# A change to a kernel

A Trainium2 kernel in raw Bass. Each change is traced through the code before it is run; then its result is given, and at the end why.

## The inputs

From the reference program:

~~~python
D_MODEL = 1024
BATCH = 1
SEQ = 256
DEPTH = 2
GRID_W = 64
CTX_LEN = 256
NORM_EPS = 1e-6
A_HEADS = 4
A_DK = 128
A_DV = 128
A_CONV = 5
A_CHUNK = 64
B_HEADS = 8
B_Q_RANK = 384
B_KV_RANK = 256
B_NOPE = 64
B_ROPE = 32
B_DV = 64
B_QBLOCK = 128
ROPE_THETA = 10000.0
C_HEADS = 16
C_DH = D_MODEL // C_HEADS
WIN_R = 8
WIN_C = 16
D_FF = 2816
N_EXPERTS = 8
TOP_K = 2
D_FF_EXPERT = 3584
N_EVEN = (DEPTH + 1) // 2
N_ODD = DEPTH // 2
IN_SPLITS = (A_HEADS * A_DK, A_HEADS * A_DK, A_HEADS * A_DV, A_HEADS * A_DV, 2 * A_HEADS, 2 * A_HEADS, B_Q_RANK, B_KV_RANK, B_ROPE)
IN_DIM = sum(IN_SPLITS)
MIX_OUT = A_HEADS * A_DV + B_HEADS * B_DV
kernel_name = 'hybrid_gdn_mla_nat_moe_dit'
F32 = jnp.float32
_drawn_inputs = setup_inputs
def setup_inputs(seed: int = 0) -> dict:
    key = jax.random.key(seed)
    ks = iter(list(jax.random.split(key, 40)))
    D = D_MODEL
    nrm = lambda shape, scale: jax.random.normal(next(ks), shape, F32) * scale
    gain = lambda shape: 1.0 + 0.02 * jax.random.normal(next(ks), shape, F32)
    dt = jnp.exp(jax.random.uniform(next(ks), (N_EVEN, 2, A_HEADS), F32, math.log(1e-3), math.log(1e-1)))
    return {
        'x': nrm((BATCH, SEQ, D), 1.0),
        'c': nrm((BATCH, D), 1.0),
        'ctx': nrm((BATCH, CTX_LEN, D), 1.0),
        'c_ctx': nrm((D,), 1.0),
        'ada_w': nrm((DEPTH, D, 6 * D), 0.5 * D ** -0.5),
        'ada_b': nrm((DEPTH, 6 * D), 0.01),
        'norm_g': gain((DEPTH, 2, D)),
        'ev_w_in': nrm((N_EVEN, D, IN_DIM), D ** -0.5),
        'ev_conv_w': nrm((N_EVEN, A_CONV, 2 * A_HEADS * A_DK + A_HEADS * A_DV), A_CONV ** -0.5),
        'ev_a_log': jnp.log(jax.random.uniform(next(ks), (N_EVEN, 2, A_HEADS), F32, 1.0, 16.0)),
        'ev_dt_bias': dt + jnp.log(-jnp.expm1(-dt)),
        'ev_gdn_norm_g': gain((N_EVEN, A_DV)),
        'ev_q_norm_g': gain((N_EVEN, B_Q_RANK)),
        'ev_w_uq': nrm((N_EVEN, B_Q_RANK, B_HEADS * (B_NOPE + B_ROPE)), B_Q_RANK ** -0.5),
        'ev_kv_norm_g': gain((N_EVEN, B_KV_RANK)),
        'ev_w_ukv': nrm((N_EVEN, B_KV_RANK, B_HEADS * (B_NOPE + B_DV)), B_KV_RANK ** -0.5),
        'ev_w_out': nrm((N_EVEN, MIX_OUT, D), MIX_OUT ** -0.5),
        'ev_ffn_wg': nrm((N_EVEN, D, D_FF), D ** -0.5),
        'ev_ffn_wu': nrm((N_EVEN, D, D_FF), D ** -0.5),
        'ev_ffn_wd': nrm((N_EVEN, D_FF, D), D_FF ** -0.5),
        'od_w_qkv': nrm((N_ODD, D, 3 * D), D ** -0.5),
        'od_rpb': nrm((N_ODD, C_HEADS, 2 * WIN_R - 1, 2 * WIN_C - 1), 0.1),
        'od_w_out': nrm((N_ODD, D, D), D ** -0.5),
        'od_router': nrm((N_ODD, D, N_EXPERTS), D ** -0.5),
        'od_exp_wg': nrm((N_ODD, N_EXPERTS, D, D_FF_EXPERT), D ** -0.5),
        'od_exp_wu': nrm((N_ODD, N_EXPERTS, D, D_FF_EXPERT), D ** -0.5),
        'od_exp_wd': nrm((N_ODD, N_EXPERTS, D_FF_EXPERT, D), D_FF_EXPERT ** -0.5),
        'final_norm_g': gain((D,)),
    }
def setup_inputs(seed=0):
    import zlib
    import numpy as np
    out = dict(_drawn_inputs(seed))
    spreads = {}
    factors = {'ev_a_log': 2.788,
     'ev_gdn_norm_g': 38.884,
     'ev_q_norm_g': 8.0,
     'ev_kv_norm_g': 8.0,
     'od_rpb': 45.304,
     'final_norm_g': 10.055}
    for name, (base, spread) in spreads.items():
        noise = np.random.default_rng([zlib.crc32(name.encode()), seed]).standard_normal(out[name].shape)
        drawn = base * np.exp(spread * noise) if base else spread * noise
        out[name] = __import__('jax').numpy.asarray(drawn.astype(out[name].dtype))
    for name, factor in factors.items():
        out[name] = (out[name] * factor).astype(out[name].dtype)
    return out
~~~

## The kernel

This version passes the check below. Parts that the changes do not touch are left out, as marked.

~~~python
import math
from contextlib import ExitStack
import concourse.bass as bass
import numpy as np
from concourse import mybir
P = 128
D = 1024
KB = D // P
L = 256
NT = 2 * L // P
T = 2 * L
EPS = 1e-6
# ... lines 13 to 18 left out
GRID_W, WIN_C, WIN_R = 64, 16, 8
# ... lines 20 to 22 left out
E, FFE = 8, 3584
# ... lines 24 to 33 left out
IDENT, UP, LO, SLO, SUP, LEV5, LEV6, ROT, IOTA, SMALL = range(10)
N_CONST = 10
R_C, R_NG, R_CONV, R_QG, R_KVG = 0, 16, 48, 108, 111
WAVES = E + 3
# ... lines 38 to 46 left out
def constants():
# ... lines 48 to 71 left out
    col = GRID_W - 1 - i % GRID_W
# ... lines 73 to 76 left out
def build(nc, A, out):
    f32, i32, f32r = mybir.dt.float32, mybir.dt.int32, mybir.dt.float32r
    ALU, ACT, AX = mybir.AluOpType, mybir.ActivationFunctionType, mybir.AxisListType
    ctx = ExitStack()
    with ctx:
# ... lines 82 to 94 left out
        X = sb("X", [P, NT, D])
        ZS = sb("ZS", [P, NT, 512], parts=[(0, NT * 512)])
        YB = sb("YB", [P, 4, T], parts=[(0, 4 * T)])
        CM = sb("CM", [P, N_CONST, P])
# ... lines 99 to 108 left out
        ONE = sb("ONE", [P, P])
# ... lines 110 to 118 left out
        SELM = sb("SELM", [P, 2, E])
        WR = sb("WR", [P, 2, WAVES + 1])
        WG = sb("WG", [P, 2, WAVES + 1])
        RF = sb("RF", [P, 4])
        RI = sb("RI", [P, 4], i32)
        RFB = sb("RFB", [P, WAVES])
        RIB = sb("RIB", [P, WAVES], i32)
# ... lines 126 to 157 left out
        RTMP = HB[:, 2560:3072].rearrange("p (a t) -> p a t", a=2)
# ... lines 159 to 196 left out
        SELT = ZS[:, 1, 0:2 * P].rearrange("p (a b) -> p a b", a=2)
# ... lines 198 to 213 left out
        PS = ctx.enter_context(nc.psum_tensor("PS", [P, 8, 512], f32))
# ... lines 215 to 393 left out
        rt_mm, rt_ev, rk_mm, rt_tab = (sem(n) for n in ("router_mm", "router_step", "rank_mm", "wave_tables"))
        SHIFT_MM, LOGITS_MM, TURNED_MM = 1, 2, 3
        WEIGHTS_EV, LOGITS_EV, GAP_EV, CHOICE_EV, KINDS_EV = 1, 2, 3, 4, 5
        e_sel, e_gmm, e_gev, e_tr, e_trev = (sem(n) for n in ("sel_ready", "gather_mm", "gathered", "sel_transposed",
                                                             "sel_t_ready"))
        e_grp, e_silu, e_h, e_htr, e_htev, e_y, e_sc, e_add, e_zero = (sem(n) for n in (
# ... lines 400 to 408 left out
        def _(sp):
# ... lines 410 to 415 left out
            def load_constants():
                sp.dma_start(CM[:, 1:, :].rearrange("p a b -> p (a b)"), A["masks"][:, P:]).then_inc(s_const, 16)
# ... lines 418 to 489 left out
            sp.wait_ge(rt_tab, 2)
            waves = sp.value_load(RI[0:1, 0:1], min_val=E, max_val=WAVES)
# ... lines 492 to 495 left out
            for t in range(2):
                sp.wait_ge(fin_ok, t + 1)
                sp.dma_start(out[0, t * P:t * P + P, :], X[:, t, :]).then_inc(s_out, 16)
            sp.wait_ge(s_out, 32)
        @block.gpsimd
        def _(pool):
            def seq(ins, count=[0]):
                count[0] += 1
                ins.then_inc(pool_seq, 1)
                pool.wait_ge(pool_seq, count[0])
            pool.memset(ROWSB[:, :], 0.0).then_inc(rows_zero, 1)
            pool.memset(ST[:, :, :], 0.0).then_inc(rows_zero, 1)
            pool.memset(ONE[:, :], 1.0).then_inc(done["pool"], 1)
# ... lines 509 to 527 left out
            pool.nop().then_inc(done["pool"], 1)
# ... lines 529 to 536 left out
            pool.nop().then_inc(x_ok, 1)
# ... lines 538 to 545 left out
            pool.nop().then_inc(done["pool"], 1)
# ... lines 547 to 554 left out
            pool.nop().then_inc(done["pool"], 1)
# ... lines 556 to 592 left out
            pool.nop().then_inc(done["pool"], 1)
# ... lines 594 to 597 left out
            def window(i):
# ... lines 599 to 601 left out
                pool.tensor_tensor(v, v, m, ALU.add).then_inc(bias_ok, 1)
# ... lines 603 to 607 left out
            pool.nop().then_inc(done["pool"], 1)
        @block.scalar
        def _(act):
            def seq(ins, count=[0]):
                count[0] += 1
                ins.then_inc(act_seq, 1)
                act.wait_ge(act_seq, count[0])
# ... lines 615 to 622 left out
            act.dma_start(CM[:, IDENT, :], A["masks"][:, IDENT * P:IDENT * P + P]).then_inc(s_ident, 16)
# ... lines 624 to 634 left out
            act.dma_start(X[:, 0:2, :], A["x"][0].rearrange("(t p) n -> p t n", p=P)).then_inc(s_x, 16)
            act.dma_start(X[:, 2:4, :], A["ctx"][0].rearrange("(t p) n -> p t n", p=P)).then_inc(s_x, 16)
# ... lines 637 to 653 left out
            def norm(stage, n, nt0, xn, nxt=None):
                begin(act, "act", stage)
                act.wait_ge(norm_rstd, ("norm0", "norm1", "norm2").index(stage) + 1)
                for i in range(n):
                    if i >= 2:
                        act.wait_ge(norm_tr, nt0 + i - 1)
                    act.activation(xn(i), X[:, i, :], ACT.Copy, scale=SS[:, 16 + i:17 + i]).then_inc(xn_ready, 1)
# ... lines 661 to 669 left out
                act.nop().then_inc(done["act"], 1)
            begin(act, "act", "norm0")
            act.wait_ge(norm_rstd, 1)
            for i in range(NT):
                if i >= 2:
                    act.wait_ge(norm_tr, i - 1)
                act.activation(XN[:, i % 2, :], X[:, i, :], ACT.Copy, scale=SS[:, 16 + i:17 + i]).then_inc(xn_ready, 1)
# ... lines 677 to 681 left out
            act.nop().then_inc(done["act"], 1)
# ... lines 683 to 719 left out
            act.activation(GB8[:, :, 0, :], GB8[:, :, 0, :], ACT.Ln, bias=ONE[:, 0:1]).then_inc(sp_ln, 1)
# ... lines 721 to 725 left out
            act.activation(SS[:, 0:16], PS[:, 7, 0:16], ACT.Sqrt, bias=EPSC[:, 1:2], scale=float(DK)).then_inc(l2_sd, 1)
            act.activation(SS[:, 16:32], PS[:, 7, 16:32], ACT.Sqrt, bias=EPSC[:, 0:1]).then_inc(l2_sd, 1)
            act.wait_ge(tok_z, NT)
            act.nop().then_inc(done["act"], 1)
            act.wait_ge(l2_sd, 2)
            act.nop().then_inc(done["act"], 1)
# ... lines 732 to 750 left out
            act.nop().then_inc(done["act"], 1)
# ... lines 752 to 762 left out
            act.nop().then_inc(done["act"], 1)
            def attention(pairs, base, pm, pt, depth, scale):
# ... lines 765 to 786 left out
                act.nop().then_inc(done["act"], 1)
# ... lines 788 to 793 left out
            def expand(s):
                for d in dirs:
# ... lines 796 to 798 left out
                    for q in range(4):
                        r = slice(32 * q, 32 * q + 32)
# ... lines 801 to 803 left out
            act.nop().then_inc(done["act"], 1)
# ... lines 805 to 813 left out
            for s in range(NT):
                level_ready(6, s)
                for d in dirs:
                    t = TILE_OF[d][s]
                    act.wait_ge(g_kqS, pair(1, d, s))
                    for h in range(4):
                        hs = slice(h * DK, h * DK + DK)
# ... lines 821 to 839 left out
            act.nop().then_inc(done["act"], 1)
# ... lines 841 to 854 left out
            for t in range(NT):
                tile = slice(t * P, t * P + P)
# ... lines 857 to 861 left out
            act.nop().then_inc(done["act"], 1)
# ... lines 863 to 874 left out
            act.nop().then_inc(done["act"], 1)
# ... lines 876 to 895 left out
            act.nop().then_inc(done["act"], 1)
# ... lines 897 to 901 left out
            act.nop().then_inc(done["act"], 1)
# ... lines 903 to 914 left out
            act.nop().then_inc(done["act"], 1)
# ... lines 916 to 924 left out
            def square(i):
                act.wait_ge(out_ev, 2 * NT + 2 + i + 1)
                seq(act.activation(QB[:, 0:D], X[:, i, :], ACT.Square, accum_out=SS[:, i:i + 1]))
# ... lines 928 to 938 left out
            for i in range(2):
                act.activation(X[:, 2 + i, :], X[:, i, :], ACT.Copy, scale=SS[:, 16 + i:17 + i]).then_inc(xn_ready, 1)
            act.wait_ge(gb_ready, 4)
            act.wait_ge(xn_ready, 14)
            act.wait_ge(rt_ev, GAP_EV)
            act.activation(RTB[:, 80:82], RTB[:, 82:84], ACT.Exp).then_inc(rt_e, 1)
# ... lines 945 to 954 stand in the diff
                        act.wait_ge(e_h, NGR * w + s - 1)
                    act.activation(SE[0:64, s % 2, :], PS[64:P, 2 + s % 2, 0:GROUP], ACT.Silu)
                    act.activation(SE[64:P, s % 2, :], PS[0:64, s % 2, 0:GROUP], ACT.Silu).then_inc(e_silu, 1)
                def hidden_columns(p):
                    act.wait_ge(e_htr, NPAIR * w + p + 1)
                    act.activation(HET[:, 7 * p:7 * p + 7, :].rearrange("p a b -> p (a b)"),
# ... lines 961 to 967 stand in the diff
                    if p:
                        hidden_columns(p - 1)
# ... lines 970 to 976 stand in the diff
                        last = act.activation(YE[r0:r0 + 64, 0, 512 * n:512 * n + 512],
                                              PS[64 * n:64 * n + 64, bank, :], ACT.Copy)
                    return last
# ... lines 980 to 985 stand in the diff
                act.wait_ge(fin_x, i + 1)
                seq(act.activation(QB[:, 0:D], X[:, i, :], ACT.Square, accum_out=SS[:, i:i + 1]))
# ... lines 988 to 990 left out
        def _(dve):
            def seq(ins, count=[0]):
                count[0] += 1
                ins.then_inc(dve_seq, 1)
                dve.wait_ge(dve_seq, count[0])
            def end(ins):
                ins.then_inc(done["dve"], 1)
# ... lines 998 to 1003 left out
            dve.nop().then_inc(done["dve"], 1)
            def ada_rows(l, g):
                dve.wait_ge(ada_mm, 12 * l + 4 * g + 4)
                dve.tensor_tensor(MOD[:, g, :], PS[:, 4 + g, :], BADD[:, g, :], ALU.add).then_inc(mod_rows, 1)
# ... lines 1008 to 1011 left out
            def ada_norm(l, which):
                sh, sc = ((0, 0), (0, 2)) if which == 0 else ((1, 2), (2, 0))
                ng = SM[:, R_NG + (2 * l + which) * KB:R_NG + (2 * l + which + 1) * KB]
                for r in range(2):
                    for c in range(2):
                        to = slice(4 * c, 4 * c + 4)
                        dve.scalar_tensor_tensor(AB[:, which, r, 0, to], MT[:, sc[0], :, sc[1] + c, r], 1.0,
                                                 ng[:, to], ALU.add, ALU.mult)
                        last = dve.tensor_copy(AB[:, which, r, 1, to], MT[:, sh[0], :, sh[1] + c, r])
                return last
            def x_low(i, nt0, high):
                tile = slice(i * P, i * P + P)
# ... lines 1024 to 1029 left out
            def norm(stage, n, nt0, l, which, dst, high=None):
# ... lines 1031 to 1034 left out
                for i in range(n):
                    dve.wait_ge(norm_tr, nt0 + i + 1)
                    for k in range(KB):
                        r = i // 2
                        last = dve.tensor_scalar(dst[:, k, i * P:i * P + P],
                                                 PS[:, 2 * (i % 2) + k // 4, (k % 4) * P:(k % 4) * P + P],
                                                 AB[:, which, r, 0, k:k + 1], AB[:, which, r, 1, k:k + 1],
                                                 ALU.mult, ALU.add)
# ... lines 1043 to 1048 left out
                dve.nop().then_inc(done["dve"], 1)
# ... lines 1050 to 1066 left out
            def modulate(k):
                for r in range(2):
                    v = hT[:, k, r * L:r * L + L]
                    last = dve.tensor_scalar(v, v, AB[:, 0, r, 0, k:k + 1], AB[:, 0, r, 1, k:k + 1], ALU.mult, ALU.add)
# ... lines 1071 to 1080 left out
            dve.nop().then_inc(done["dve"], 1)
            begin(dve, "dve", "win")
            dve.memset(CIN, 0.0).then_inc(cin_zero, 1)
            for b in range(12):
# ... lines 1085 to 1088 left out
                for j in range(TAPS):
# ... lines 1090 to 1093 left out
                    else:
                        ins = dve.scalar_tensor_tensor(acc, of, w, acc, ALU.mult, ALU.add)
                        if j < TAPS - 1:
                            seq(ins)
                ins.then_inc(conv_done, 1)
            dve.wait_ge(conv_done, 12)
            dve.nop().then_inc(done["dve"], 1)
            begin(dve, "dve", "tok")
            for j in range(NT, 3 * NT):
# ... lines 1103 to 1106 left out
                if j == 2 * NT - 1:
# ... lines 1108 to 1110 left out
                    dve.tensor_tensor(GB8[:, :, 2, :], P2[:, :, 0:8], dt, ALU.add).then_inc(sp_in, 1)
# ... lines 1112 to 1120 left out
            seq(dve.scalar_tensor_tensor(GB8[:, :, 2, :], GB8[:, :, 2, :], 0.0, GB8[:, :, 0, :], ALU.max, ALU.add))
# ... lines 1122 to 1127 left out
            dve.nop().then_inc(done["dve"], 1)
# ... lines 1129 to 1152 left out
            dve.nop().then_inc(done["dve"], 1)
# ... lines 1154 to 1169 left out
            for j in range(H_B + 1):
# ... lines 1171 to 1174 left out
                ins = dve.tensor_tensor(v, v, RTMP[rs, j % 2, :], ALU.add)
                ins.then_inc(rot_ev, 1)
# ... lines 1177 to 1182 left out
            dve.nop().then_inc(done["dve"], 1)
            def attention(pairs, base, pm, add_bias, out_of, scale):
# ... lines 1185 to 1212 left out
                dve.nop().then_inc(done["dve"], 1)
# ... lines 1214 to 1221 left out
            dve.nop().then_inc(done["dve"], 1)
            begin(dve, "dve", "gdn")
            def expand(s):
                for d in dirs:
# ... lines 1226 to 1228 left out
                    for q in range(4):
                        r = slice(32 * q, 32 * q + 32)
# ... lines 1231 to 1243 left out
            for s in range(NT):
                for d in dirs:
# ... lines 1246 to 1249 left out
                    for h in range(4):
                        v = VBETA[:, h, :] if d == 0 else VTOK[:, t, h * DK:h * DK + DK]
                        last = dve.scalar_tensor_tensor(DIR[d]["R"][:, h, :], PS[:, 4 * d, h * DK:h * DK + DK],
                                                        NBE[:, d, t, h:h + 1], v, ALU.mult, ALU.add)
# ... lines 1254 to 1260 left out
                for d in dirs:
                    b, t = DIR[d], TILE_OF[d][s]
                    dve.wait_ge(g_o, both(d, s + 1))
                    for h in range(4):
                        last = dve.scalar_tensor_tensor(b["S"][:, h, :], b["S"][:, h, :], EG[:, d, 2, t, h:h + 1],
                                                        PS[:, 4 * d, h * DK:h * DK + DK], ALU.mult, ALU.add)
                    last.then_inc(g_So, 1)
                    dve.wait_ge(g_qe, both(d, s + 1))
                    dve.tensor_tensor(OD[:, d, t, :], OD[:, d, t, :], PS[:, 4 * d + 1, :], ALU.add).then_inc(g_So, 1)
# ... lines 1270 to 1273 left out
            dve.nop().then_inc(done["dve"], 1)
            begin(dve, "dve", "gout")
            for t in range(NT):
                dve.tensor_tensor(OD[:, 0, t, :], OD[:, 0, t, :], OD[:, 1, t, :], ALU.add).then_inc(go_sum, 1)
            dve.wait_ge(go_sd, 1)
            seq(dve.reciprocal(SS[:, 32:48], SS[:, 16:32]))
            for t in range(NT):
                for h in range(4):
                    hs = slice(h * DK, h * DK + DK)
# ... lines 1283 to 1291 left out
            dve.nop().then_inc(done["dve"], 1)
            def add_out(stage, base, nt):
                dve.wait_ge(gb_ready, 1 if stage == "out0" else 3)
                for i in range(2 * nt):
                    n, t = i // nt, i % nt
                    cols = slice(512 * n, 512 * n + 512)
                    dve.wait_ge(out_mm, base + i + 1)
                    seq(dve.tensor_tensor(ZS[:, i % 2, :], PS[:, i % 4, :], GB[:, t // 2, cols], ALU.mult))
                    dve.tensor_tensor(X[:, t, cols], X[:, t, cols], ZS[:, i % 2, :], ALU.add).then_inc(out_ev, 1)
# ... lines 1301 to 1303 left out
            dve.nop().then_inc(done["dve"], 1)
# ... lines 1305 to 1326 left out
            for n in range(2):
                for t in range(NT):
                    dve.wait_ge(down_mm, NDOWN + NT * n + t)
                    cols = slice(512 * n, 512 * n + 512)
                    seq(dve.tensor_tensor(ZS[:, t % 2, :], PS[:, 4 * n + t, :], GB[:, t // 2, cols], ALU.mult))
                    dve.tensor_tensor(X[:, t, cols], X[:, t, cols], ZS[:, t % 2, :], ALU.add).then_inc(down_ev, 1)
            dve.wait_ge(down_ev, 2 * NT)
            dve.nop().then_inc(done["dve"], 1)
# ... lines 1335 to 1341 left out
            dve.nop().then_inc(done["dve"], 1)
            begin(dve, "dve", "natt")
            def add_bias(i, v):
                dve.wait_ge(bias_ok, i + 1)
                seq(dve.scalar_tensor_tensor(v[:, :, 0:L], BM[:, i % NBIAS, :, :], float(DH) ** 0.5, v[:, :, 0:L],
                                             ALU.mult, ALU.add))
            attention(N_PAIRS, NM, PC, add_bias, lambda h, t: turned(OC[:, h, t * P:t * P + P]), DH ** -0.5)
            begin(dve, "dve", "out1")
            rc = RTB[:, 256:320].rearrange("p (e k) -> p e k", e=E)
            rw = RW[:, :, :].rearrange("p k e -> p e k")
            def modulation(i):
                return AB[:, 1, 0, i, :].rearrange("p (a k) -> p a k", a=1).to_broadcast([P, E, KB])
            seq(dve.tensor_tensor(rc, rw, modulation(1), ALU.mult))
            seq(dve.tensor_reduce(RTB[:, 320:328], rc, AX.X, ALU.add))
# ... lines 1356 to 1362 stand in the diff
            dve.reciprocal(SS[:, 16:18], SS[:, 8:10]).then_inc(norm_rstd, 1)
            def r8(at, n=2):
                return RTB[:, at:at + 8 * n].rearrange("p (t e) -> p t e", t=n)
# ... lines 1366 to 1370 left out
            dve.tensor_copy(LGT, PS[0:E, 0, 0:L]).then_inc(rt_ev, 1)
            seq(dve.tensor_scalar(PRIO, CM[:, IOTA, 0:8], -1.0, 8.0, ALU.mult, ALU.add))
            def pick(mx, pk):
                seq(dve.tensor_reduce(mx, LG, AX.X, ALU.max))
                for t in range(2):
                    seq(dve.scalar_tensor_tensor(TMP[:, t, :], LG[:, t, :], mx[:, t:t + 1], PRIO, ALU.is_equal, ALU.mult))
                seq(dve.tensor_reduce(RTB[:, 88:90], TMP, AX.X, ALU.max))
                for t in range(2):
                    seq(dve.tensor_scalar(pk[:, t, :], TMP[:, t, :], RTB[:, 88 + t:89 + t], None, ALU.is_equal))
            dve.wait_ge(rt_mm, TURNED_MM)
            dve.wait_ge(norm_rstd, 4)
            for t in range(2):
                last = dve.scalar_tensor_tensor(LG[:, t, :], PS[:, 1, 8 * t:8 * t + 8], SS[:, 16 + t:17 + t], RCON,
                                                ALU.mult, ALU.add)
            seq(last)
            pick(M1, PK1)
            seq(dve.scalar_tensor_tensor(LG, PK1, -3e38, LG, ALU.mult, ALU.add))
            pick(M2, PK2)
            dve.tensor_tensor(RTB[:, 82:84], M2, M1, ALU.subtract).then_inc(rt_ev, 1)
            seq(dve.tensor_tensor(SELM[:, :, :], PK1, PK2, ALU.add))
            dve.nop().then_inc(rt_ev, 1)
            def select(col, kind):
                for t in range(2):
                    if kind == 0:
                        last = dve.tensor_scalar(SEL[:, t, :], CM[:, IOTA, :], WR[:, t, col], None, ALU.is_equal)
                    else:
                        last = dve.tensor_scalar(SEL[:, 2 + t, :], CM[:, IOTA, :], WR[:, t, col], WG[:, t, col],
                                                 ALU.is_equal, ALU.mult)
                last.then_inc(e_sel, 1)
            def take_rows(n):
                for half in range(2):
                    dve.wait_ge(e_gmm, 2 * n + half + 1)
                    for k in range(4 * half, 4 * half + 4):
                        last = dve.tensor_scalar(XG[:, k, :], PS[:, half, (k % 4) * P:(k % 4) * P + P],
                                                 AB[:, 1, 0, 0, k:k + 1], AB[:, 1, 0, 1, k:k + 1], ALU.mult, ALU.add)
                    last.then_inc(e_gev, 1)
            dve.wait_ge(rk_mm, 1)
            RK = WR[:, :, 0:E]
            for t in range(2):
                last = dve.scalar_tensor_tensor(RK[:, t, :], PS[:, 2, 8 * t:8 * t + 8], 1.0, SELM[:, t, :], ALU.add,
                                                ALU.mult)
            seq(last)
# ... lines 1413 to 1419 stand in the diff
            G1, G2 = RTB[:, 90:92], RTB[:, 92:94]
            seq(dve.tensor_scalar(G1, RTB[:, 80:82], 1.0, None, ALU.add))
            take_rows(0)
            dve.wait_ge(rt_mm, LOGITS_MM)
            dve.memset(ACC, 0.0).then_inc(e_add, 4)
# ... lines 1425 to 1429 left out
            WT = WG[:, :, 0:E]
            for t in range(2):
                last = dve.tensor_scalar(TMP[:, t, :], PK1[:, t, :], G1[:, t:t + 1], None, ALU.mult)
            seq(last)
            for t in range(2):
                last = dve.scalar_tensor_tensor(WT[:, t, :], PK2[:, t, :], G2[:, t:t + 1], TMP[:, t, :], ALU.mult, ALU.add)
# ... lines 1436 to 1449 stand in the diff
            def each(v):
# ... lines 1451 to 1487 stand in the diff
                        dve.wait_ge(e_htr, NPAIR * w + s // 2 - 1)
                    to = HE[s // 2 % 2][:, GROUP * (s % 2):GROUP * (s % 2) + GROUP]
                    dve.tensor_tensor(to[64:P, :], SE[0:64, s % 2, :], PS[0:64, 2 + s % 2, 0:GROUP], ALU.mult)
                    dve.tensor_tensor(to[0:64, :], SE[64:P, s % 2, :], PS[64:P, s % 2, 0:GROUP],
                                      ALU.mult).then_inc(e_h, 1)
# ... lines 1493 to 1501 stand in the diff
            seq(last)
            for i in range(4):
                cols = slice(512 * (i % 2), 512 * (i % 2) + 512)
                dve.wait_ge(e_sc, 4 * waves + i + 1)
                seq(dve.tensor_tensor(ACC[:, i // 2, cols], PS[:, SCB[i], :], GE[:, cols], ALU.mult))
                last = dve.tensor_tensor(X[:, i // 2, cols], X[:, i // 2, cols], ACC[:, i // 2, cols], ALU.add)
# ... lines 1508 to 1511 left out
            for t in range(2):
                dve.wait_ge(fin_sd, t + 1)
                seq(dve.reciprocal(SS[:, 16 + t:17 + t], SS[:, 8 + t:9 + t]))
                dve.scalar_tensor_tensor(X[:, t, :], X[:, t, :], SS[:, 16 + t:17 + t], FG, ALU.mult,
                                         ALU.mult).then_inc(fin_ok, 1)
        @block.tensor
        def _(pe):
            mm = pe.matmul
            def end():
                pe.nop().then_inc(done["pe"], 1)
            def ident(n=P):
                return CM[0:n, IDENT, 0:n]
# ... lines 1524 to 1528 left out
            def ada_products(l, i):
                g, q = i // 4, i % 4
                w = wait_chunk(pe, first[f"ada{l}_{i}"])
                for k in range(2):
                    for c in range(4):
                        last = mm(PS[32 * c:32 * c + 32, 4 + g, :], ST[:, 2 * q + k, :],
# ... lines 1535 to 1546 left out
            def split_mm(to, parts, ks, n_k, **where):
                for k in ks:
                    (wh, wl), (mh, ml) = parts(k)
                    mm(to, wl, mh, start=(k == 0), stop=False)
                    mm(to, wh, ml, start=False, stop=False)
                    last = mm(to, wh, mh, start=False, stop=(k == n_k - 1))
# ... lines 1553 to 1579 left out
            for k in range(KB):
                high, low = unit_parts(pe, ("win", 0))
                pe.wait_ge(x_ready, k + 1)
                last = split_mm(PS[:, 0, :], lambda k: ((high[:, k, 0:P], low[:, k, 0:P]), x_parts("win", k, slice(0, T))),
                                [k], KB)
            last.then_inc(win_mm, 1)
            for b in range(1, 12):
# ... lines 1587 to 1589 left out
                blk = slice((b % 2) * P, (b % 2) * P + P)
                split_mm(PS[:, b % 4, :], lambda k: ((high[:, k, blk], low[:, k, blk]), x_parts("win", k, slice(0, T))),
# ... lines 1592 to 1596 left out
            def by_tokens(key, x_of, n, free, done_mm):
                for half in range(2):
                    high, low = unit_parts(pe, (key, half))
                    for t in range(NT):
                        if half == 0 and free(t):
                            pe.wait_ge(*free(t))
                        last = split_mm(PS[:, t, 0:n],
                                        lambda k: (x_of(k, slice(t * P, t * P + P)),
# ... lines 1605 to 1610 left out
            for c in range(3):
                by_tokens(f"tok{c}", lambda k, cols: x_parts("win", k, cols), TOKC[c][1],
                          lambda t: ((cin_ready, 9 + t), (tok_z, t + 1), (tok_ev, t + 1))[c], tok_mm)
                if c:
                    for b in range(4 * c - 4, 4 * c):
                        pe.wait_ge(l2_sq, b + 1)
                        for t in range(NT):
                            last = mm(PS[:, 7, 4 * b + t:4 * b + t + 1], SQ[:, b % 4, t * P:t * P + P], ONE[:, 0:1],
# ... lines 1619 to 1627 left out
            for b in range(8):
                if b >= 4:
                    pe.wait_ge(l2_ok, b - 3)
                for t in range(NT):
                    last = mm(PS[:, 2 + b % 4, t * P:t * P + P],
# ... lines 1633 to 1638 left out
            after = [CM[:, SLO, :], CM[:, SUP, :]]
            for d in dirs:
                for i, lhs in enumerate((CM[:, UP if d == 0 else LO, :], after[d], ONE[:, :])):
                    last = mm(PS[:, 7, 48 * d + 16 * i:48 * d + 16 * i + 16].rearrange("p (t h) -> p t h", t=NT), lhs,
                              GB8[:, :, 0, 4 * d:4 * d + 4], start=True, stop=True)
                last.then_inc(a_sum, 1)
            for v in range(2 * NT):
                t, d = v // 2, v % 2
                tc = slice(t * P, t * P + P)
# ... lines 1648 to 1653 left out
                mm(PS[:, 4 + 2 * d, :], after[d], GU[d].rearrange("p h n -> p (h n)"), start=True, stop=True).then_inc(a_seg, 1)
# ... lines 1655 to 1696 left out
            for j in range(H_B + 1):
# ... lines 1698 to 1700 left out
                mm(PS[0:QD, 4 + j % 2, 0:L], CM[0:QD, ROT, 0:QD], of, start=True, stop=True).then_inc(rot_mm, 1)
# ... lines 1702 to 1790 left out
            for s in range(NT):
                for d in dirs:
                    b, t = DIR[d], TILE_OF[d][s]
                    tc = slice(t * P, t * P + P)
# ... lines 1795 to 1830 left out
            def gate_rows(g, c0, n, bank=4):
                for r in range(n):
                    for c in range(2):
                        q = 32 * (c0 + c) + r
                        last = mm(PS[:, bank + 2 * r + c, :], ident()[:, q:q + 1].to_broadcast([P, P]), MOD[:, g, :],
# ... lines 1836 to 1851 left out
            for f in range(FF // P):
# ... lines 1853 to 1855 left out
                for u in range(2):
                    last = split_mm(PS[:, 2 * (f % 2) + u, :],
                                    lambda k: ((high[:, k, u, :], low[:, k, u, :]), x_parts("up", k, slice(0, T))),
# ... lines 1859 to 1867 left out
            for j in range(NDOWN):
                high, low = unit_parts(pe, ("down", j))
                pe.wait_ge(h2_low, j + 1)
                for n in range(2):
                    for t in range(NT):
                        tile, cols = slice(t * P, t * P + P), slice(512 * n, 512 * n + 512)
# ... lines 1874 to 1885 left out
            for i in range(16):
# ... lines 1887 to 1890 left out
                blk = slice((i % 2) * P, (i % 2) * P + P)
                split_mm(PS[:, i % 4, 0:n], lambda k: ((high[:, k, blk], low[:, k, blk]), x_parts("up", k, slice(0, n))),
# ... lines 1893 to 1898 left out
            def scores(h, a, t, n):
                rs = slice(64 * a, 64 * a + 64)
# ... lines 1901 to 1905 left out
            for i in range(4):
                n, t = i // 2, i % 2
                w = wait_chunk(pe, first["out1"] + n)
                for k in range(KB):
                    last = mm(PS[:, i, :], OC[:, k, t * P:t * P + P], w[:, k, :], start=(k == 0), stop=(k == KB - 1))
                last.then_inc(out_mm, 1)
            for t in range(2):
                pe.wait_ge(gb_ready, 3 + t)
                pe.wait_ge(out_ev, 2 * NT + 2 + t + 1)
                for k in range(KB):
                    last = pe.transpose(PS[:, 4 + 2 * t + k // 4, (k % 4) * P:(k % 4) * P + P], X[:, t, k * P:k * P + P],
                                        ident())
                last.then_inc(norm_tr, 1)
                if t == 0:
                    pe.wait_ge(rt_ev, WEIGHTS_EV)
                    mm(PS[:, 2, 32:40], ONE[:, :], RTB[:, 320:328], start=True, stop=True).then_inc(rt_mm, 1)
            pe.wait_ge(ft_act, 2)
            for t in range(2):
# ... lines 1924 to 1926 left out
                for k in range(KB):
                    last = mm(PS[0:E, 0, t * P:t * P + P], RW[:, k, :], fT[:, k, t * P:t * P + P], start=(k == 0),
                              stop=(k == KB - 1))
            last.then_inc(rt_mm, 1)
            pe.wait_ge(rt_ev, LOGITS_EV)
            for t in range(2):
# ... lines 1933 to 1944 stand in the diff
                pe.wait_ge(arrived_e[at], (16 * (NEC // RING_E)) * w + 16 * (i // RING_E + 1))
                return view
            def gather(n, half):
                for k in range(4 * half, 4 * half + 4):
                    for t in range(2):
                        last = mm(PS[:, half, (k % 4) * P:(k % 4) * P + P], X[:, 2 + t, k * P:k * P + P],
# ... lines 1951 to 1957 stand in the diff
                           stop=True).then_inc(e_sc, 1)
            pe.wait_ge(e_sel, 1)
            pe.wait_ge(xn_ready, 14)
# ... lines 1961 to 1967 stand in the diff
                        pe.wait_ge(e_htev, NPAIR * w + p)
                    for j in range(7):
                        last = pe.transpose(PS[:, 4 + j // 4, (j % 4) * P:(j % 4) * P + P],
                                            HE[p % 2].rearrange("p (i k) -> p k i", k=7)[:, j, :], ident())
                    last.then_inc(e_htr, 1)
                def gate_up(c, rows, part, wgu):
                    for k in range(4):
                        for u in range(2):
                            at, bank, r0 = (64 * u, c, 0) if rows == 0 else (64 - 64 * u, 2 + c, 64)
                            last = mm(PS[at:at + 64, bank, 0:GROUP], XG[:, 4 * part + k, r0:r0 + 64],
# ... lines 1978 to 1980 left out
                for p in range(NPAIR):
                    for part in range(2):
# ... lines 1983 to 1987 left out
                        with pe.If(more > 0):
# ... lines 1989 to 1996 left out
                            pe.wait_ge(e_h, NGR * w + 2 * p)
                        if p + part == 0:
# ... lines 1999 to 2006 stand in the diff
                            last.then_inc(e_tr, 1)
                        if part == 0 and p:
# ... lines 2009 to 2015 left out
                for q in range(NPAIR):
                    halves_of = [arrive(w, 2 * NUP + 2 * q + i).rearrange("p (a n) -> p a n", n=512) for i in range(2)]
                    pe.wait_ge(e_htev, NPAIR * w + q + 1)
                    def down(bank, r0):
                        for i in range(2):
                            for a in range(7):
                                k, n = (7 * i + a) // 2, (7 * i + a) % 2
                                last = mm(PS[64 * n:64 * n + 64, bank, :], HET[:, 7 * q + k, r0:r0 + 64],
                                          halves_of[i][:, a, :], start=(q + k == 0), stop=(q == NPAIR - 1 and k == 6))
                        return last
                    with pe.If(more > 0):
# ... lines 2027 to 2037 stand in the diff
        "ev_gdn_norm_g", "ev_q_norm_g", "ev_w_uq", "ev_kv_norm_g", "ev_w_ukv", "ev_w_out", "ev_ffn_wg", "ev_ffn_wu",
        "ev_ffn_wd", "od_w_qkv", "od_rpb", "od_w_out", "od_router", "od_exp_wg", "od_exp_wu", "od_exp_wd",
        "final_norm_g")
def kernel(**inputs):
# ... lines 2042 to 2045 left out
    for name, a in list(zip(_CONSTS, constants())) + [(n, inputs[n]) for n in _INS]:
        a = np.ascontiguousarray(a)
        arrays[f"in_{name}"] = a
        A[name] = nc.dram_tensor(f"in_{name}", a.shape, mybir.dt.from_np(a.dtype), kind="ExternalInput").ap()
    out = nc.dram_tensor("out", (1, L, D), mybir.dt.float32, kind="ExternalOutput").ap()
# ... lines 2051 to 2053 left out
~~~

## The check

Each version is built for the chip and then run in the instruction-level simulator with its race detector on. The run must end, and the outputs must be finite and agree with the reference within bounds. A version can fail by a data race, a semaphore race, a deadlock, NaN or inf, wrong values, a read of memory that it has not written, or a refusal by the build. The simulator fills memory that was never written with NaN and refuses most reads of bytes that still belong to an earlier tile. The race detector takes semaphore waits and drains, with what follows from them, as order. Queue order serves between TensorE's matmuls and transposes, except in the row-tile case below; on another engine it does not order a compute instruction's write after an earlier compute instruction's read, whatever the distance. It also counts as data races, when nothing orders them, two engines on one PSUM bank and 32-partition quadrant, reads included; two matmuls from different row tiles of one tiling mode into one bank and quadrant; and two Pool instructions in which different Q7 cores both read or both write the same 16 partitions, the cores being counted from each operand's start partition. A wait on an engine's compute instruction covers its earlier compute instructions. Most reads of SBUF or PSUM bytes last written under another tensor's name are refused, padding included.

## Change 1, to the kernel above

~~~diff
--- before.py
+++ after.py
@@ -945,10 +945,7 @@
             act.wait_ge(rt_e, 1)
             act.nop().then_inc(done["act"], 1)
             act.wait_ge(e_zero, 1)
-            act.wait_ge(rt_tab, 2)
-            waves = act.value_load(RI[0:1, 0:1], min_val=E, max_val=WAVES)
-            with act.Fori(0, waves) as w:
-                more = act.value_load(RIB[0:1, bass.ds(w, 1)], min_val=0, max_val=1)
+            def wave(w, more, scattering):
                 def silu(s):
                     act.wait_ge(e_grp, NGR * w + s + 1)
                     if s >= 2:
@@ -961,7 +958,8 @@
                                    PS[:, 4:6, :].rearrange("p a b -> p (a b)")[:, 0:7 * P], ACT.Copy).then_inc(e_htev, 1)
                 for p in range(NPAIR):
                     if p == 0:
-                        act.wait_ge(e_sc, 4 * w + 4)
+                        if scattering:
+                            act.wait_ge(e_sc, 4 * w + 4)
                         act.wait_ge(e_tr, w + 1)
                         act.activation(SELT, PS[:, 6, 0:2 * P].rearrange("p (a b) -> p a b", a=2),
                                        ACT.Copy).then_inc(e_trev, 1)
@@ -970,7 +968,8 @@
                     silu(2 * p)
                     silu(2 * p + 1)
                 hidden_columns(NPAIR - 1)
-                act.wait_ge(rt_tab, 2)
+                if scattering:
+                    act.wait_ge(rt_tab, 2)
                 act.wait_ge(dn_mm, NPAIR * w + NPAIR)
                 def take_y(bank, r0):
                     for n in range(2):
@@ -980,6 +979,12 @@
                 with act.If(more > 0):
                     take_y(7, 64)
                 take_y(6, 0).then_inc(e_y, 1)
+            act.wait_ge(rt_ev, KINDS_EV)
+            wave(0, act.value_load(RIB[0:1, 0:1], min_val=0, max_val=1), False)
+            act.wait_ge(rt_tab, 2)
+            waves = act.value_load(RI[0:1, 0:1], min_val=E, max_val=WAVES)
+            with act.Fori(1, waves) as w:
+                wave(w, act.value_load(RIB[0:1, bass.ds(w, 1)], min_val=0, max_val=1), True)
             act.nop().then_inc(done["act"], 1)
             act.activation(SS[:, 20:21], EPSC[:, 0:1], ACT.Sqrt)
             for i in range(2):
@@ -1356,7 +1361,6 @@
             dve.tensor_tensor(rw, rw, modulation(0), ALU.mult).then_inc(rt_ev, 1)
             dve.memset(YE, 0.0)
             add_out("out1", 2 * NT, 2)
-            dve.memset(SELT, 0.0).then_inc(e_y, 1)
             dve.wait_ge(norm_tr, 14)
             dve.tensor_copy(fT[:, 0:4, P:2 * P], PS[:, 6, :].rearrange("p (k t) -> p k t", k=4)).then_inc(norm_ev, 1)
             dve.wait_ge(norm_sd, 4)
@@ -1413,7 +1417,8 @@
             seq(dve.tensor_scalar(RK, RK, -1.0, None, ALU.add))
             select(slice(0, 1), 0)
             CNT = RTB[:, 328:336]
-            seq(dve.tensor_copy(CNT, PS[:, 2, 16:24]))
+            dve.wait_ge(rk_mm, 2)
+            seq(dve.tensor_copy(CNT, PS[:, 3, 16:24]))
             seq(dve.tensor_scalar(RFB[:, 0:E], CNT, float(P // 2), None, ALU.is_gt))
             dve.tensor_copy(RIB[:, 0:E], RFB[:, 0:E]).then_inc(rt_ev, 1)
             dve.wait_ge(rt_e, 1)
@@ -1436,14 +1441,6 @@
             seq(last)
             select(slice(0, 1), 1)
             OV, ORD = RTB[:, 104:112], RTB[:, 112:120]
-            seq(dve.tensor_scalar(OV, CNT, float(P), None, ALU.is_gt))
-            dve.memset(WR[:, :, WAVES:WAVES + 1], -1.0)
-            dve.memset(WG[:, :, WAVES:WAVES + 1], 0.0)
-            seq(dve.memset(ORD, 0.0))
-            for e in range(1, E):
-                seq(dve.tensor_tensor(ORD[:, e:e + 1], ORD[:, e - 1:e], OV[:, e - 1:e], ALU.add))
-            seq(dve.tensor_reduce(RF[:, 0:1], OV, AX.X, ALU.add))
-            seq(dve.tensor_scalar(RF[:, 0:1], RF[:, 0:1], float(E), None, ALU.add))
             J = WAVES - E
             def by_expert(at):
                 return RTB[:, at:at + 8 * J].rearrange("p (j e) -> p j e", j=J)
@@ -1451,37 +1448,47 @@
                 return v.rearrange("p (a e) -> p a e", a=1).to_broadcast([P, J, E])
             OH, EX, PR, PG = by_expert(128), by_expert(152), [by_expert(176 + 24 * t) for t in range(2)], \
                 [by_expert(224 + 24 * t) for t in range(2)]
-            for j in range(J):
-                ins = dve.scalar_tensor_tensor(OH[:, j, :], ORD, float(j), OV, ALU.is_equal, ALU.mult)
-            seq(ins)
-            ins = dve.tensor_tensor(EX, OH, each(CM[:, IOTA, 0:8]), ALU.mult)
-            for t in range(2):
-                dve.scalar_tensor_tensor(PR[t], each(RK[:, t, :]), float(1 - P), OH, ALU.add, ALU.mult)
-                ins = dve.tensor_tensor(PG[t], each(WT[:, t, :]), OH, ALU.mult)
-            seq(ins)
-            dve.tensor_reduce(RF[:, 1:1 + J], EX, AX.X, ALU.add)
-            for t in range(2):
-                dve.tensor_reduce(WG[:, t, E:WAVES], PG[t], AX.X, ALU.add)
-                ins = dve.tensor_reduce(WR[:, t, E:WAVES], PR[t], AX.X, ALU.add)
-            seq(ins)
-            for t in range(2):
-                dve.tensor_scalar(WR[:, t, E:WAVES], WR[:, t, E:WAVES], -1.0, None, ALU.add)
-            seq(dve.tensor_scalar(OV, CNT, float(P + P // 2), None, ALU.is_gt))
-            for j in range(J):
-                ins = dve.scalar_tensor_tensor(OH[:, j, :], ORD, float(j), OV, ALU.is_equal, ALU.mult)
-            seq(ins)
-            seq(dve.tensor_reduce(RFB[:, E:WAVES], OH, AX.X, ALU.add))
-            dve.tensor_copy(RIB[:, E:], RFB[:, E:]).then_inc(rt_tab, 1)
-            dve.tensor_copy(RI[:, 0:4], RF[:, 0:4]).then_inc(rt_tab, 1)
-            dve.wait_ge(rt_tab, 2)
-            waves = dve.value_load(RI[0:1, 0:1], min_val=E, max_val=WAVES)
+            def overflow_order():
+                seq(dve.tensor_scalar(OV, CNT, float(P), None, ALU.is_gt))
+                dve.memset(WR[:, :, WAVES:WAVES + 1], -1.0)
+                dve.memset(WG[:, :, WAVES:WAVES + 1], 0.0)
+                seq(dve.memset(ORD, 0.0))
+                for e in range(1, E):
+                    seq(dve.tensor_tensor(ORD[:, e:e + 1], ORD[:, e - 1:e], OV[:, e - 1:e], ALU.add))
+                seq(dve.tensor_reduce(RF[:, 0:1], OV, AX.X, ALU.add))
+                seq(dve.tensor_scalar(RF[:, 0:1], RF[:, 0:1], float(E), None, ALU.add))
+            def overflow_rows():
+                for j in range(J):
+                    ins = dve.scalar_tensor_tensor(OH[:, j, :], ORD, float(j), OV, ALU.is_equal, ALU.mult)
+                seq(ins)
+                ins = dve.tensor_tensor(EX, OH, each(CM[:, IOTA, 0:8]), ALU.mult)
+                for t in range(2):
+                    dve.scalar_tensor_tensor(PR[t], each(RK[:, t, :]), float(1 - P), OH, ALU.add, ALU.mult)
+                    ins = dve.tensor_tensor(PG[t], each(WT[:, t, :]), OH, ALU.mult)
+                seq(ins)
+            def overflow_tables():
+                dve.tensor_reduce(RF[:, 1:1 + J], EX, AX.X, ALU.add)
+                for t in range(2):
+                    dve.tensor_reduce(WG[:, t, E:WAVES], PG[t], AX.X, ALU.add)
+                    ins = dve.tensor_reduce(WR[:, t, E:WAVES], PR[t], AX.X, ALU.add)
+                seq(ins)
+                for t in range(2):
+                    dve.tensor_scalar(WR[:, t, E:WAVES], WR[:, t, E:WAVES], -1.0, None, ALU.add)
+                seq(dve.tensor_scalar(OV, CNT, float(P + P // 2), None, ALU.is_gt))
+                for j in range(J):
+                    ins = dve.scalar_tensor_tensor(OH[:, j, :], ORD, float(j), OV, ALU.is_equal, ALU.mult)
+                seq(ins)
+                seq(dve.tensor_reduce(RFB[:, E:WAVES], OH, AX.X, ALU.add))
+                dve.tensor_copy(RIB[:, E:], RFB[:, E:]).then_inc(rt_tab, 1)
+                dve.tensor_copy(RI[:, 0:4], RF[:, 0:4]).then_inc(rt_tab, 1)
             def add_scattered(n):
                 for i in range(4):
                     dve.wait_ge(e_sc, 4 * n + i + 1)
                     v = ACC[:, i // 2, 512 * (i % 2):512 * (i % 2) + 512]
                     dve.tensor_tensor(v, v, PS[:, SCB[i], :], ALU.add).then_inc(e_add, 1)
-            with dve.Fori(0, waves) as w:
-                add_scattered(w)
+            def wave(w, col, scattering, between):
+                if scattering:
+                    add_scattered(w)
                 for s in range(NGR):
                     dve.wait_ge(e_silu, NGR * w + s + 1)
                     if s >= 4 and s % 2 == 0:
@@ -1493,9 +1500,16 @@
                     if s == 1:
                         dve.wait_ge(e_tr, w + 1)
                         for kind in range(2):
-                            select(bass.ds(w + 1, 1), kind)
+                            select(col, kind)
+                    if s in between:
+                        between[s]()
                 take_rows(w + 1)
-            dve.wait_ge(e_add, 4 * waves + 4)
+            wave(0, slice(1, 2), False, {1: overflow_order, 2: overflow_rows, 3: overflow_tables})
+            dve.wait_ge(rt_tab, 2)
+            waves = dve.value_load(RI[0:1, 0:1], min_val=E, max_val=WAVES)
+            with dve.Fori(1, waves) as w:
+                wave(w, bass.ds(w + 1, 1), True, {})
+            dve.wait_ge(e_add, 4 * waves)
             for t in range(2):
                 seq(dve.tensor_tensor(ACC[:, t, :], ACC[:, t, :], GE, ALU.mult))
                 last = dve.tensor_tensor(X[:, t, :], X[:, t, :], ACC[:, t, :], ALU.add)
@@ -1933,12 +1947,11 @@
                 last = pe.transpose(PS[:, 1, 8 * t:8 * t + 8], LGT[:, t * P:t * P + P], ident(E))
             last.then_inc(rt_mm, 1)
             pe.wait_ge(rt_ev, CHOICE_EV)
-            mm(PS[:, 2, 0:8], CM[:, SUP, :], SELM[:, 0, :], start=True, stop=True)
-            mm(PS[:, 2, 8:16], CM[:, SUP, :], SELM[:, 1, :], start=True, stop=False)
-            mm(PS[:, 2, 8:16], ONE[:, :], SELM[:, 0, :], start=False, stop=True)
-            mm(PS[:, 2, 16:24], ONE[:, :], SELM[:, 0, :], start=True, stop=False)
-            mm(PS[:, 2, 16:24], ONE[:, :], SELM[:, 1, :], start=False, stop=True).then_inc(rk_mm, 1)
-            pe.wait_ge(rk_mm, 1)
+            mm(PS[:, 2, 0:16], CM[:, SUP, :], SELM[:, :, :].rearrange("p t e -> p (t e)"), start=True, stop=False)
+            mm(PS[:, 2, 8:16], ONE[:, :], SELM[:, 0, :], start=False, stop=True).then_inc(rk_mm, 1)
+            mm(PS[:, 3, 16:24], ONE[:, :], SELM[:, 0, :], start=True, stop=False)
+            mm(PS[:, 3, 16:24], ONE[:, :], SELM[:, 1, :], start=False, stop=True).then_inc(rk_mm, 1)
+            pe.wait_ge(rk_mm, 2)
             end()
             def arrive(w, i):
                 at, view = expert_slot(i)
@@ -1951,7 +1964,7 @@
                                   SEL[:, t, :], start=(t == 0), stop=(t == 1))
                 last.then_inc(e_gmm, 1)
             def scatter(n):
-                pe.wait_ge(e_y, n + 1)
+                pe.wait_ge(e_y, n)
                 for t in range(2):
                     for c in range(2):
                         mm(PS[:, SCB[2 * t + c], :], SELT[:, t, :], YE[:, 0, 512 * c:512 * c + 512], start=True,
@@ -1961,7 +1974,8 @@
             gather(0, 0)
             gather(0, 1)
             pe.wait_ge(rt_ev, KINDS_EV)
-            def wave(w, more):
+            pe.nop().then_inc(e_sc, 4)
+            def wave(w, more, scattering):
                 def columns(p):
                     pe.wait_ge(e_h, NGR * w + 2 * p + 2)
                     if p:
@@ -1999,8 +2013,9 @@
                             pe.wait_ge(e_gev, 2 * w + 2)
                         gate_up(1, 0, part, wgu).then_inc(e_grp if part else gu_mm, 1)
                         if part == 0 and p == 0:
-                            scatter(w)
-                            pe.wait_ge(e_add, 4 * w + 8)
+                            if scattering:
+                                scatter(w)
+                                pe.wait_ge(e_add, 4 * w + 4)
                             pe.wait_ge(e_sel, 2 * w + 2)
                             for t in range(2):
                                 last = pe.transpose(PS[:, 6, t * P:t * P + P], SEL[:, 2 + t, :], ident())
@@ -2027,11 +2042,11 @@
                         down(7, 64)
                     down(6, 0).then_inc(dn_mm, 1)
             for w in range(E - 1):
-                wave(w, pe.value_load(RIB[0:1, w:w + 1], min_val=0, max_val=1))
+                wave(w, pe.value_load(RIB[0:1, w:w + 1], min_val=0, max_val=1), w > 0)
             pe.wait_ge(rt_tab, 2)
             waves = pe.value_load(RI[0:1, 0:1], min_val=E, max_val=WAVES)
             with pe.Fori(E - 1, waves) as w:
-                wave(w, pe.value_load(RIB[0:1, bass.ds(w, 1)], min_val=0, max_val=1))
+                wave(w, pe.value_load(RIB[0:1, bass.ds(w, 1)], min_val=0, max_val=1), True)
             scatter(waves)
 _CONSTS = ("masks", "rope", "window")
 _INS = ("x", "c", "ctx", "c_ctx", "ada_w", "ada_b", "norm_g", "ev_w_in", "ev_conv_w", "ev_a_log", "ev_dt_bias",
~~~

### Trace

1. The hunks in order.
- H1 (ACT): the loop body becomes `wave(w, more, scattering)`; the early `rt_tab` wait and the RI load leave.
- H2, H3 (ACT): the `e_sc` and `rt_tab` waits become conditional.
- H4 (ACT): wave 0 is peeled behind `rt_ev >= KINDS_EV`, then `Fori(1, waves)`.
- H5 (DVE): `memset(SELT)` goes, with its `e_y` increment.
- H6 (DVE): CNT is read from bank 3 behind `rk_mm >= 2`.
- H7, H8 (DVE): the overflow tables (RTB, WR, WG, RF, RFB, RI, RIB, `rt_tab`) move into three functions; `add_scattered` becomes conditional.
- H9 (DVE): wave 0 is peeled, with the functions after s = 1, 2, 3; the final wait becomes `e_add >= 4 * waves`.
- H10 (PE): rank matmuls into banks 2 and 3, two `rk_mm` increments.
- H11 (PE): `scatter` waits `e_y >= n`.
- H12 (PE): `pe.nop().then_inc(e_sc, 4)`.
- H13, H14 (PE): wave 0 skips the scatter; the `e_add` wait becomes `4 * w + 4`.

2. H10, values. The first matmul writes bank 2 columns 0:16 with `start=True`. The second adds `ONE` times `SELM[:, 0, :]` onto 8:16 without start, and those bits were set by the first. The sum is the old one. The counts form their own group in bank 3. All operands are fp32 in SBUF and both outputs fit one bank.

3. H10 and H6, banks. DVE reads `PS[:, 2, 8 * t:8 * t + 8]` after `rk_mm >= 1`, which is the last bank 2 write of this group, while PE writes bank 3: different banks. CNT waits for 2. The earlier user of bank 3 is `add_out("out1")`, reading `PS[:, i % 4, :]` at i = 3. PE has waited `rt_ev >= CHOICE_EV`, a nop after `seq(dve.tensor_tensor(SELM ...))`, and that seq wait covers the earlier DVE instructions. PE's next writes to banks 2 and 3 (`gate_up`, rows 1) follow `pe.wait_ge(rt_ev, KINDS_EV)`. That value comes from the RIB copy, after both DVE reads, so these are ordered.

4. `e_y` counts. The memset's increment is gone, so `take_y` of wave w brings `e_y` to w + 1. `scatter(1)` waits for 1 (wave 0's YE), `scatter(4)` for 4, and `scatter(waves)` for waves. All are reachable and refer to the previous wave.

5. `e_sc` counts. The nop gives 4 and `scatter(n)` for n ≥ 1 gives 4n + 1 to 4n + 4. `add_scattered(1)` waits 5 to 8, ACT wave 1 waits 8, and the final loop waits `4 * waves + i + 1`. The waits on value 4 or lower are all skipped in wave 0. Can the nop's +4 race with a later +1? The next increment is in `scatter(1)`, behind `e_y >= 1`, which follows ACT's wait on `dn_mm`, raised by a matmul issued after the nop. The Trainium skill's page "PSUM — Partial Sum Buffer" says a nop's increment is no completion signal. Here it carries no data: every remaining wait is met by a matmul's own increment.

6. `e_add` counts. `memset(ACC).then_inc(e_add, 4)` gives 4, and `add_scattered(w)` ends at 4w + 4 for w ≥ 1. PE wave 1 waits 8 and wave 7 waits 32, so bank 6 is free before the transposes. The total after wave waves − 1 is 4·waves, matching the final wait. `add_scattered(1)` reads ACC, written by that memset. A wait on DVE lies between: `overflow_order` starts with a `seq`, which covers the earlier memset.

7. SELT without the memset. The first read is `scatter(1)`. ACT writes SELT in wave 0 from bank 6 (`e_trev`), and `e_y` = 1 comes from a later ACT instruction, so the write is covered. The write in wave 0 against earlier use of `ZS[:, 1]` by `add_out`: ACT waits `e_tr >= 1`, PE waited `e_sel >= 2` before it, and DVE raised that after many seq waits. YE's memset precedes those too, so `take_y` in wave 0 is ordered after it.

8. Bank 6 in wave 0. The transposes no longer wait on `e_add`. Among its earlier readers is DVE's `fT` copy, which precedes KINDS_EV through seq waits. The lines for `gb_ready` readers are left out; ACT waits `gb_ready >= 4` before `rt_e`, and DVE waits `rt_e` before `e_sel` = 2. This closes.

9. RIB reads. ACT loads `RIB[0:1, 0:1]` after KINDS_EV = 5, the increment on `tensor_copy(RIB[:, 0:E], ...)`. The later write `RIB[:, E:]` touches other columns. Loads in the loop follow `rt_tab >= 2`.

10. The moved functions against their new DVE neighbours.
- After s = 1 come `select(slice(1, 2), kind)`, reading WR and WG column 1, then `seq` on OV. The memsets write column 11, and they follow that seq.
- `overflow_order` ends on a seq; `overflow_rows` reads ORD and OV, writes RTB 128:152, then 152:176, 176:224, 224:272, each block closed by `seq(ins)`. PG's second tile overlaps `rc` (256:320), whose readers lie long behind.
- `overflow_tables` writes WR and WG columns 8:11 and rewrites OV after `seq(ins)`, which covers the reads in `overflow_rows`. The unsequenced `tensor_scalar` on WR is covered by the next seq.
- RI copies `RF[:, 0:4]`: column 0 from `overflow_order`, 1:4 from the reduce.
- Later selects at columns 8 to 11 follow `dve.wait_ge(rt_tab, 2)`.
- The s-loop instructions between touch HE, SE and banks 0 to 3 only. NGR is not printed; the test `s >= 4` in the body indicates that s = 3 occurs.

11. SEL rewritten in wave 0. The removed DVE waits in this wave are `rt_tab >= 2` and `e_sc` 1 to 4. `select` at s = 1 rewrites SEL after `e_tr >= 1`, a PE instruction after `gather(0, ·)` and the transposes that read SEL. It also overwrites DVE's own earlier selects. DVE waits on `e_tr`, which followed PE's wait on `e_sel >= 2`, so that follows transitively.

12. Deadlock. `rt_tab` now needs `e_silu` up to 4 in wave 0. ACT no longer waits for `rt_tab` in wave 0, and PE waits for it only after wave 6. SP waits `rt_tab >= 2` before loading `waves`. Whether wave 0's weight chunks are issued before that wait is decided in lines left out. Its place near the end of SP's stream, four lines before the output stores, and the passing PE code that runs seven waves before needing `waves`, show nothing that forces a cycle.

13. Build. `wave(0, ...)` holds `act.If(more > 0)` outside a loop, and PE's static waves show that form building. `Fori(1, waves)` has the form of `Fori(E - 1, waves)`. The increment in `take_y(6, 0)` lies outside the If, so counts do not depend on it. No seq call is moved into a dynamic loop.

14. Weighing. The counts of `e_y`, `e_sc` and `e_add` agree on the first, middle and last waves, and no printed access is left unordered. The riskiest new access is the first read of SELT in `scatter(1)`, closed by `pe.wait_ge(e_y, n)`; next is the bank 3 read, closed by `dve.wait_ge(rk_mm, 2)`. The remaining uncertainty is SP's unseen issue order and the treatment of the nop's +4. The forecast is a pass.

Verdict before the run: it passes the check (chance of passing: 74 in 100).

### Result

The version passed the check. It also gave the right result on a Trainium2 chip.

## Why change 1 passed

A near version failed with a data race:

~~~text
PsumBankConflict: PSUM bank conflict (core 0): DVE READ(PS) and the earlier PE WRITE(PS) both use PSUM bank 2, partitions 0-31, and nothing orders them: the earlier instruction is PE instruction #4411 and engine DVE is only synchronized with PE instructions through #4409.
Prior Instruction I-9714 :  PE Matmult out=[dt.float32@PS_set+1040:[[4096, 128], [1, 8]]] in=[dt.float32@SELM_set+8:[[16, 128], [1, 8]], dt.float32@ONE_set:[[128, 128], [1, 128]]] start_tensor_calc=False stop_tensor_calc=True tile_size=(128, 128) tile_position=(0, 0)  update:S[rank_mm]++1
[cut]
~~~

From that version to this one:

~~~diff
--- before.py
+++ after.py
@@ -1419,5 +1419,5 @@
             CNT = RTB[:, 328:336]
             dve.wait_ge(rk_mm, 2)
-            seq(dve.tensor_copy(CNT, PS[:, 2, 16:24]))
+            seq(dve.tensor_copy(CNT, PS[:, 3, 16:24]))
             seq(dve.tensor_scalar(RFB[:, 0:E], CNT, float(P // 2), None, ALU.is_gt))
             dve.tensor_copy(RIB[:, 0:E], RFB[:, 0:E]).then_inc(rt_ev, 1)
@@ -1950,6 +1950,6 @@
             mm(PS[:, 2, 0:16], CM[:, SUP, :], SELM[:, :, :].rearrange("p t e -> p (t e)"), start=True, stop=False)
             mm(PS[:, 2, 8:16], ONE[:, :], SELM[:, 0, :], start=False, stop=True).then_inc(rk_mm, 1)
-            mm(PS[:, 2, 16:24], ONE[:, :], SELM[:, 0, :], start=True, stop=False)
-            mm(PS[:, 2, 16:24], ONE[:, :], SELM[:, 1, :], start=False, stop=True).then_inc(rk_mm, 1)
+            mm(PS[:, 3, 16:24], ONE[:, :], SELM[:, 0, :], start=True, stop=False)
+            mm(PS[:, 3, 16:24], ONE[:, :], SELM[:, 1, :], start=False, stop=True).then_inc(rk_mm, 1)
             pe.wait_ge(rk_mm, 2)
             end()
~~~

The change makes `rk_mm` fire twice: once after the rank matmuls, once after the count matmuls. VectorE therefore reads `PS[:, 2, 8 * t:8 * t + 8]` after only `dve.wait_ge(rk_mm, 1)`, while TensorE may still be running the two count matmuls. The destination `mm(PS[:, 3, 16:24], ONE[:, :], ...)` keeps this right: those writes land in another bank, and `tensor_copy(CNT, PS[:, 3, 16:24])` follows `dve.wait_ge(rk_mm, 2)`.

The deciding rule comes from the check and from the Trainium skill's page "PSUM — Partial Sum Buffer": two engines may not use one bank and quadrant unordered, even at disjoint columns.

The near version wrote the counts to `PS[:, 2, 16:24]`. Its message names PE #4411 (I-9714): offset 1040 = 2·512 + 16, input `SELM_set+8`, updating `rank_mm`, so the last count matmul. DVE was synchronized only through #4409, two instructions earlier, which fits the first `rk_mm` increment. The message as printed does not name the DVE instruction, but the RK computation on columns 0:16 is the only PSUM read that the code has between `dve.wait_ge(rk_mm, 1)` and `dve.wait_ge(rk_mm, 2)`.

The original kernel also kept the counts in bank 2. There a single `then_inc(rk_mm, 1)` sat on the last of its five matmuls, so the same wait covered them all.

The trace in hindsight. Step 3 decided it: the read after `rk_mm >= 1` is in bank 2 while TensorE writes bank 3, the separation the near version lacked. Steps 4 to 6 recount correctly.

Steps 8, 10 and 12 rested on left-out lines: the `gb_ready` readers, the value of NGR, and SP's issue order around `rt_tab`. Step 13 argued from the form of the passing code. The run settles these for these inputs: `overflow_tables` ran, no cycle formed, the nop's +4 on `e_sc` raised no semaphore race, and the peeled `act.If` built. Step 14 ranked SELT and the bank 3 read above the early bank 2 read.

To carry over. When one matmul completion increment is split so that another engine reads PSUM earlier, list the matmuls issued after the first increment and check that none writes the bank and quadrant being read, whatever the columns, with nothing ordering it behind the read.
